# A change to a kernel

A Trainium2 kernel in Tile. Each change is traced through the code before it is run; then its result is given, and at the end why.

## The inputs

From the reference program:

~~~python
D_MODEL = 2048
BATCH = 1
SEQ = 256
DEPTH = 1
D_SSM = 1024
SSM_GROUP = 16
N_SSM_GROUPS = D_SSM // SSM_GROUP
SSM_STATE = 64
DT_MIN = 1e-3
DT_MAX = 1e-1
N_HEADS = 8
HEAD_DIM = 128
D_ATT = N_HEADS * HEAD_DIM
Q_BLOCK = 128
N_BRANCHES = 2
D_IN_PROJ = D_SSM + 3 * D_ATT + N_BRANCHES * D_MODEL
N_EXPERT_GROUPS = 4
EXPERTS_PER_GROUP = 8
N_EXPERTS = N_EXPERT_GROUPS * EXPERTS_PER_GROUP
TOP_K_IN_GROUP = 2
D_FF_EXPERT = 512
EPS = 1e-6
kernel_name = "hybrid_s5_stickbreaking_hmoe_block"
~~~

The reference program's inputs, by name, type and shape:

~~~text
x: float32 [1, 256, 2048]
attn_norm_g: float32 [1, 2048]
w_in: float32 [1, 2048, 8192]
lambda_re: float32 [1, 64, 64]
lambda_im: float32 [1, 64, 64]
log_dt: float32 [1, 64]
ssm_b_re: float32 [1, 64, 64, 16]
ssm_b_im: float32 [1, 64, 64, 16]
ssm_c_re: float32 [1, 64, 16, 64]
ssm_c_im: float32 [1, 64, 16, 64]
ssm_d: float32 [1, 1024]
w_glu: float32 [1, 1024, 1024]
q_norm_g: float32 [1, 128]
k_norm_g: float32 [1, 128]
w_branch_ssm: float32 [1, 1024, 2048]
w_branch_att: float32 [1, 1024, 2048]
w_out: float32 [1, 2048, 2048]
ffn_norm_g: float32 [1, 2048]
router_group_w: float32 [1, 2048, 4]
router_group_b: float32 [1, 4]
router_expert_w: float32 [1, 2048, 32]
router_expert_b: float32 [1, 32]
expert_w_gate: float32 [1, 32, 2048, 512]
expert_w_up: float32 [1, 32, 2048, 512]
expert_w_down: float32 [1, 32, 512, 2048]
~~~

## The kernel

This version passes the check below.

~~~python
import math
from contextlib import ExitStack
import concourse.bass as bass
import concourse.tile as tile
from concourse import mybir
from concourse._compat import with_exitstack
from concourse.masks import make_identity
F32 = mybir.dt.float32
F32R = mybir.dt.float32r
I32 = mybir.dt.int32
AF = mybir.ActivationFunctionType
OP = mybir.AluOpType
AX = mybir.AxisListType
PSUM = bass.MemoryType.PSUM
P = 128
T = 256
D = 2048
EPS = 1e-6
NE = 32
CAP = 32
BIG = 1.0e4
NEG = -1.0e30
MAGIC = 12582912.0
@with_exitstack
def hybrid_block(ctx, tc, A, out):
    nc = tc.nc
    vec, act, pe, sp, pool = nc.vector, nc.scalar, nc.tensor, nc.sync, nc.gpsimd
    U = [ctx.enter_context(tc.tile_pool(name=f"u{i}", bufs=1)) for i in range(10)]
    def unit(i, shape, dt, name):
        return U[i].tile(shape, dt, name=name, tag="u")
    def slot(h, shape, dt, name):
        return U[6].tile(shape, dt, name=name, tag=f"h{h}")
    cp = ctx.enter_context(tc.tile_pool(name="cp", bufs=1))
    wctx = ExitStack()
    wp = wctx.enter_context(tc.tile_pool(name="wp", bufs=3))
    pacc = ctx.enter_context(tc.tile_pool(name="pacc", bufs=4, space=PSUM))
    pbg = ctx.enter_context(tc.tile_pool(name="pbg", bufs=2, space=PSUM))
    ctx.enter_context(tc.manual_schedule())
    def acc_tile(name="acc"):
        return pacc.tile([P, 512], F32, name=name, tag="acc")
    def bg_tile(k):
        return pbg.tile([P, 512], F32, name="bg" + "ab"[k], tag="bg" + "ab"[k])
    blocks = []
    def add_block(src, nk, begin, mm, fin):
        blocks.append((src, nk, begin, mm, fin))
    subs = []
    raw_t, hl_t = {}, {}
    def dma(i):
        if i >= len(subs):
            return
        src, s = subs[i][:2]
        raw_t[i] = wp.tile([P, 2, 512], F32, name="raw", tag="raw")
        sp.dma_start(raw_t[i], src[:, 2 * s:2 * s + 2, :])
    def split(i):
        if i >= len(subs):
            return
        raw = raw_t.pop(i)
        h = wp.tile([P, 2, 512], F32R, name="wh", tag="wh")
        l = wp.tile([P, 2, 512], F32R, name="wl", tag="wl")
        act.copy(h, raw)
        vec.tensor_tensor(l, raw, h, op=OP.subtract)
        hl_t[i] = (h, l)
    xh = unit(0, [P, 16, T], F32R, "xh")
    xl = unit(1, [P, 16, T], F32R, "xl")
    xT = unit(4, [P, 16, T], F32, "xT")
    g1 = cp.tile([P, 16], F32, name="g1")
    small = cp.tile([P, 3, 32], F32, name="lamdt")
    dsk = cp.tile([P, 8], F32, name="dsk")
    qkg = cp.tile([P, 2], F32, name="qkg")
    g2 = cp.tile([P, 16], F32, name="g2")
    wrg = cp.tile([P, 16, 36], F32, name="wrg")
    rbias = cp.tile([P, 36], F32, name="rbias")
    ident = cp.tile([P, P], F32, name="ident")
    make_identity(nc, ident)
    ones = cp.tile([P, P], F32, name="ones")
    pool.memset(ones, 1.0)
    uge = cp.tile([P, P], F32, name="uge")
    pool.affine_select(out=uge, in_=ones, pattern=[[-1, P]], compare_op=OP.is_ge, fill=0.0,
                       base=0, channel_multiplier=1)
    ult = cp.tile([P, P], F32, name="ult")
    pool.affine_select(out=ult, in_=ones, pattern=[[1, P]], compare_op=OP.is_gt, fill=0.0,
                       base=0, channel_multiplier=-1)
    nmask = cp.tile([P, P], F32, name="nmask")
    pool.memset(nmask, 0.0)
    pool.affine_select(out=nmask, in_=nmask, pattern=[[1, P]], compare_op=OP.is_gt, fill=NEG,
                       base=0, channel_multiplier=-1)
    iota = cp.tile([P, 32], F32, name="iota")
    pool.iota(iota, pattern=[[1, 32]], base=0, channel_multiplier=0, allow_small_or_imprecise_dtypes=True)
    iotan = cp.tile([P, 32], F32, name="iotan")
    vec.tensor_scalar(iotan, iota, -BIG, None, op0=OP.add)
    desc = cp.tile([P, 8], F32, name="desc")
    vec.tensor_scalar(desc, iota[:, 0:8], -1.0, 8.0, op0=OP.mult, op1=OP.add)
    def rsqrt(y, v, t):
        act.activation(t, v, AF.Sqrt)
        vec.reciprocal(y, t)
        vec.tensor_tensor(t, y, y, op=OP.mult)
        vec.tensor_tensor(t, t, v, op=OP.mult)
        vec.tensor_scalar(t, t, -0.5, 1.5, op0=OP.mult, op1=OP.add)
        vec.tensor_tensor(y, y, t, op=OP.mult)
    rstd = cp.tile([P, 2], F32, name="rstd")
    rstdB = cp.tile([P, T], F32, name="rstdB")
    uy = unit(2, [P, 2, 8, T], F32, "uy")
    uT, yT = uy[:, 0], uy[:, 1]
    prog = {"step": 0}
    def b_orient(src, nk, lh, ll, fin, flag=None):
        st = {}
        def begin():
            if flag:
                need(flag)
            st["a"] = [acc_tile() for _ in range(2)]
        def mm(s, h, l):
            for kk in range(2):
                k = 2 * s + kk
                for t in range(2):
                    a = st["a"][t]
                    tt = slice(t * P, t * P + P)
                    pe.matmul(a, lh(k)[:, tt], h[:, kk], start=(k == 0), stop=False)
                    pe.matmul(a, lh(k)[:, tt], l[:, kk], start=False, stop=False)
                    pe.matmul(a, ll(k)[:, tt], h[:, kk], start=False, stop=(k == nk - 1))
        add_block(src, nk, begin, mm, lambda: fin(st["a"]))
    def a_orient(src, nk, rh, rl, fin, banks, flag=None):
        st = {}
        def begin():
            if flag:
                need(flag)
            st["a"] = banks()
        def mm(s, h, l):
            for kk in range(2):
                k = 2 * s + kk
                for m in range(4):
                    a = st["a"][m][:, 0:T]
                    mc = slice(m * P, m * P + P)
                    pe.matmul(a, h[:, kk, mc], rh(k), start=(k == 0), stop=False)
                    pe.matmul(a, h[:, kk, mc], rl(k), start=False, stop=False)
                    pe.matmul(a, l[:, kk, mc], rh(k), start=False, stop=(k == nk - 1))
        add_block(src, nk, begin, mm, lambda: fin(st["a"]))
    acc4 = lambda: [acc_tile() for _ in range(4)]
    bg4 = lambda: [bg_tile(0), bg_tile(0), bg_tile(1), bg_tile(1)]
    def u_fin(n):
        def f(a):
            for m in range(4):
                vec.tensor_tensor(uT[:, 4 * n + m, :], a[m][:, 0:T], rstdB, op=OP.mult)
            if n == 1:
                prog["u"] = True
        return f
    for n in range(2):
        a_orient(A["win"][n], 16, lambda k: xh[:, k], lambda k: xl[:, k], u_fin(n), bg4 if n == 0 else acc4)
    S = {}
    def qkv_fin(which, half):
        def f(a):
            if which == 0 and half == 0:
                S["vq"] = unit(9, [P, 4, 1024], F32, "vq")
                S["qk"] = unit(3, [P, 2, 2, 1024], F32, "qk")
            if which == 2 and half == 0:
                S["v"] = S["vq"][:, 0:2]
            for t in range(2):
                dst = (S["v"][:, t] if which == 2 else S["qk"][:, which, t])[:, 512 * half:512 * half + 512]
                act.activation(dst, a[t], AF.Copy, scale=rstd[:, t:t + 1])
            prog[("qkv", which, half)] = True
        return f
    for which in range(3):
        for half in range(2):
            b_orient(A["win"][2 + 2 * which + half], 16, lambda k: xh[:, k], lambda k: xl[:, k], qkv_fin(which, half))
    def gate_fin(which, n):
        def f(a):
            if n == 0:
                need("qkT" if which == 1 else "att")
                S["gate", which] = unit(3 if which == 1 else 4, [P, 2, D], F32, f"gate{which}")
            for t in range(2):
                act.activation(S["gate", which][:, t, 512 * n:512 * n + 512], a[t], AF.Sigmoid,
                               scale=rstd[:, t:t + 1])
        return f
    for n in range(4):
        b_orient(A["win"][12 + n], 16, lambda k: xh[:, k], lambda k: xl[:, k], gate_fin(1, n))
    YA = {}
    def att_fin(n):
        def f(a):
            c = slice(512 * n, 512 * n + 512)
            for t in range(2):
                g = S["gate", 1][:, t, c]
                vec.tensor_tensor(g, a[t], g, op=OP.mult)
        return f
    for n in range(4):
        b_orient(A["wba"][n], 8, lambda k: YA[k][0], lambda k: YA[k][1], att_fin(n), "att")
    for n in range(4):
        b_orient(A["win"][8 + n], 16, lambda k: xh[:, k], lambda k: xl[:, k], gate_fin(0, n))
    def glu_fin(n):
        def f(a):
            if n == 0:
                ys = unit(7, [P, 2, 8, T], F32R, "ys")
                S["ys"] = (ys[:, 0], ys[:, 1])
            for m in range(4):
                b = 4 * n + m
                act.activation(uT[:, b], a[m][:, 0:T], AF.Sigmoid)
                vec.tensor_tensor(uT[:, b], uT[:, b], yT[:, b], op=OP.mult)
                act.copy(S["ys"][0][:, b], uT[:, b])
                vec.tensor_tensor(S["ys"][1][:, b], uT[:, b], S["ys"][0][:, b], op=OP.subtract)
        return f
    for n in range(2):
        a_orient(A["wglu"][n], 8, lambda k: S["z"][0][:, k], lambda k: S["z"][1][:, k], glu_fin(n), acc4, "z")
    def ssm_fin(n):
        def f(a):
            c = slice(512 * n, 512 * n + 512)
            if n == 0:
                S["mh"] = unit(0, [P, 16, T], F32R, "mh")
                S["ml"] = unit(1, [P, 16, T], F32R, "ml")
            for t in range(2):
                g = S["gate", 0][:, t, c]
                m = S["gate", 1][:, t, c]
                vec.tensor_tensor(g, a[t], g, op=OP.mult)
                vec.tensor_tensor(m, m, g, op=OP.add)
            for t in range(2):
                later(1, lambda t=t: merge_tr(n, t))
        return f
    def merge_tr(n, t):
        ps = bg_tile(t)
        for i in range(4):
            k = 4 * n + i
            pe.transpose(ps[:, P * i:P * i + P], S["gate", 1][:, t, P * k:P * k + P], ident)
        tt = slice(P * t, P * t + P)
        pv = ps.rearrange("p (i c) -> p i c", i=4)
        act.copy(S["mh"][:, 4 * n:4 * n + 4, tt], pv)
        vec.tensor_tensor(S["ml"][:, 4 * n:4 * n + 4, tt], pv, S["mh"][:, 4 * n:4 * n + 4, tt], op=OP.subtract)
    for n in range(4):
        b_orient(A["wbs"][n], 8, lambda k: S["ys"][0][:, k], lambda k: S["ys"][1][:, k], ssm_fin(n))
    ssq = cp.tile([P, 2, 4], F32, name="ssq")
    def out_fin(n):
        def f(a):
            c = slice(512 * n, 512 * n + 512)
            x2 = S["x2"]
            if n == 0:
                xt2 = unit(2, [P, 4, 4, T], F32, "xt2")
                S["xt2"] = [xt2[:, i] for i in range(4)]
                S["lg"] = [bg_tile(1), bg_tile(1)]
            for t in range(2):
                vec.tensor_tensor(x2[:, t, c], x2[:, t, c], a[t], op=OP.add)
            for t in range(2):
                later(1, lambda t=t: x2_tr(n, t))
            for t in range(2):
                later(2, lambda t=t: route_mm(n, t))
        return f
    def x2_tr(n, t):
        ps = bg_tile(0)
        for i in range(4):
            k = 4 * n + i
            pe.transpose(ps[:, P * i:P * i + P], S["x2"][:, t, P * k:P * k + P], ident)
        act.copy(S["xt2"][n][:, :, P * t:P * t + P], ps.rearrange("p (i c) -> p i c", i=4))
        junk = slot(n, [P, 512], F32, "junk")
        act.activation(junk, S["x2"][:, t, 512 * n:512 * n + 512], AF.Square, accum_out=ssq[:, t, n:n + 1])
    def route_mm(n, t):
        for i in range(4):
            k = 4 * n + i
            pe.matmul(S["lg"][t][:, 0:36], S["xt2"][n][:, i, P * t:P * t + P], wrg[:, k], start=(k == 0), stop=(k == 15))
    for n in range(4):
        b_orient(A["wout"][n], 16, lambda k: S["mh"][:, k], lambda k: S["ml"][:, k], out_fin(n))
    for bi, (src, nk, begin, mm, fin) in enumerate(blocks):
        for s in range(nk // 2):
            subs.append((src, s, nk, begin, mm, fin))
    def x_prep(c):
        ks = slice(4 * c, 4 * c + 4)
        for k in range(4 * c, 4 * c + 4):
            vec.tensor_scalar(xT[:, k], xT[:, k], g1[:, k:k + 1], None, op0=OP.mult)
        act.copy(xh[:, ks], xT[:, ks])
        vec.tensor_tensor(xl[:, ks], xT[:, ks], xh[:, ks], op=OP.subtract)
    sp.dma_start(g1, A["g1"])
    sp.dma_start(xT[:, 0:4], A["xT"][:, 0:4])
    dma(0)
    dma(1)
    for c in range(1, 4):
        sp.dma_start(xT[:, 4 * c:4 * c + 4], A["xT"][:, 4 * c:4 * c + 4])
        if c == 1:
            dma(2)
    x_prep(0)
    split(0)
    dma(3)
    split(1)
    dma(4)
    BC = unit(8, [P, 8, 32, 16], F32, "BC")
    xtok = unit(3, [P, 2, D], F32, "xtok")
    def side_loads():
        pool.dma_start(small, A["lamdt"])
        pool.dma_start(BC[:, 0:4], A["bc"])
        for t in range(2):
            pool.dma_start(xtok[:, t], A["x"][t])
        pool.dma_start(dsk, A["ssm_d"])
        pool.dma_start(qkg, A["qkg"])
        pool.dma_start(g2, A["g2"])
        pool.dma_start(wrg, A["wr"])
        pool.dma_start(rbias, A["rb"])
    rtmp = cp.tile([P, 3, 2], F32, name="rtmp")
    def init_stats():
        side_loads()
        for _ in range(3):
            yield 0
        for t in range(2):
            act.activation(xtok[:, t], xtok[:, t], AF.Square, accum_out=rtmp[:, 0, t:t + 1])
        vec.tensor_scalar(rtmp[:, 1], rtmp[:, 0], 1.0 / D, EPS, op0=OP.mult, op1=OP.add)
        rsqrt(rstd, rtmp[:, 1], rtmp[:, 2])
        yield 2.0
        ps = bg_rst = acc_tile("rsb")
        for t in range(2):
            pe.transpose(ps[:, P * t:P * t + P], rstd[:, t:t + 1].to_broadcast([P, P]), ident)
        vec.tensor_copy(rstdB, ps[:, 0:T])
        yield 0.5
        vec.tensor_tensor(wrg, wrg, g2[:, :, None].to_broadcast([P, 16, 36]), op=OP.mult)
        vec.tensor_scalar(qkg[:, 0:1], qkg[:, 0:1], float(P) ** -0.5, None, op0=OP.mult)
        yield 0.8
    coef = [cp.tile([P, 2, 2, 16], F32, name=f"coef{h}") for h in range(2)]
    prod = [cp.tile([P, 2, 2, 16], F32, name=f"prod{h}") for h in range(2)]
    def ssm():
        sm = unit(7, [P, 40, 32], F32, "sm")
        smi = cp.tile([P, 32], I32, name="smi")
        cnt = [0]
        def new():
            cnt[0] += 1
            return sm[:, cnt[0] - 1]
        def tt(o, a, b, op):
            vec.tensor_tensor(o, a, b, op=op)
            return o
        def mul(a, b, o=None):
            return tt(new() if o is None else o, a, b, OP.mult)
        def dexp(x):
            xc, n, r, p = new(), new(), new(), new()
            vec.tensor_scalar(xc, x, -87.0, 88.0, op0=OP.max, op1=OP.min)
            vec.tensor_scalar(n, xc, 1.0 / math.log(2.0), MAGIC, op0=OP.mult, op1=OP.add)
            vec.tensor_scalar(n, n, -MAGIC, None, op0=OP.add)
            vec.scalar_tensor_tensor(r, n, -0.693359375, xc, op0=OP.mult, op1=OP.add)
            vec.scalar_tensor_tensor(r, n, 2.12194440e-4, r, op0=OP.mult, op1=OP.add)
            vec.tensor_scalar(p, r, 1.0 / 5040, None, op0=OP.mult)
            for c in (1.0 / 720, 1.0 / 120, 1.0 / 24, 1.0 / 6, 0.5, 1.0):
                vec.scalar_tensor_tensor(p, p, c, r, op0=OP.add, op1=OP.mult)
            vec.tensor_scalar(p, p, 1.0, None, op0=OP.add)
            vec.tensor_scalar(n, n, 127.0, 8388608.0, op0=OP.add, op1=OP.mult)
            vec.tensor_copy(smi, n)
            return mul(p, smi.bitcast(F32))
        lr, li, ldt = small[:, 0], small[:, 1], small[:, 2]
        dt = dexp(ldt)
        yield 2.5
        mag = dexp(mul(lr, dt))
        yield 2.5
        th, n, r, sn, sh = mul(li, dt), new(), new(), new(), new()
        vec.tensor_scalar(n, th, 1.0 / (2 * math.pi), MAGIC, op0=OP.mult, op1=OP.add)
        vec.tensor_scalar(n, n, -MAGIC, None, op0=OP.add)
        vec.scalar_tensor_tensor(r, n, -6.28125, th, op0=OP.mult, op1=OP.add)
        vec.scalar_tensor_tensor(r, n, -(2 * math.pi - 6.28125), r, op0=OP.mult, op1=OP.add)
        vec.tensor_scalar(r, r, 3.1415925, -3.1415925, op0=OP.min, op1=OP.max)
        act.activation(sn, r, AF.Sin)
        act.activation(sh, r, AF.Sin, scale=0.5)
        cs = mul(sh, sh)
        vec.tensor_scalar(cs, cs, -2.0, 1.0, op0=OP.mult, op1=OP.add)
        ar, ai = mul(mag, cs), mul(mag, sn)
        yield 2.5
        den, t = mul(lr, lr), mul(li, li)
        tt(den, den, t, OP.add)
        vec.reciprocal(den, den)
        nr = new()
        vec.tensor_scalar(nr, ar, -1.0, None, op0=OP.add)
        cr, ci, t2 = mul(nr, lr), mul(ai, lr), new()
        tt(cr, cr, mul(ai, li, t), OP.add)
        tt(ci, ci, mul(nr, li, t2), OP.subtract)
        mul(cr, den, cr)
        mul(ci, den, ci)
        a2r, a2i = mul(ar, ar), mul(ar, ai)
        tt(a2r, a2r, mul(ai, ai, t), OP.subtract)
        vec.tensor_scalar(a2i, a2i, 2.0, None, op0=OP.mult)
        for h in range(2):
            hs = slice(16 * h, 16 * h + 16)
            vec.tensor_copy(coef[h][:, 0, 0], a2r[:, hs])
            vec.tensor_copy(coef[h][:, 0, 1], a2i[:, hs])
            vec.tensor_scalar(coef[h][:, 1, 0], a2i[:, hs], -1.0, None, op0=OP.mult)
            vec.tensor_copy(coef[h][:, 1, 1], a2r[:, hs])
        yield 3.5
        def bc(a):
            return a[:, :, None].to_broadcast([P, 32, 16])
        bre, bim, t1, t2 = (BC[:, 4 + i] for i in range(4))
        BBD = unit(9, [P, 4, 32, 32], F32, "BBD")
        CBD = unit(5, [P, 4, 32, 32], F32, "CBD")
        pool.memset(BBD.rearrange("p a b c -> p (a b c)"), 0.0)
        pool.memset(CBD.rearrange("p a b c -> p (a b c)"), 0.0)
        def diag(X, s, g):
            return X[64 * g:64 * g + 64, s, :, 16 * g:16 * g + 16]
        def part(a, g):
            return a[64 * g:64 * g + 64]
        Br, Bi, Cr, Ci = (BC[:, i] for i in range(4))
        tt(t1, Br, bc(cr), OP.mult)
        tt(t2, Bi, bc(ci), OP.mult)
        tt(bre, t1, t2, OP.subtract)
        yield 1.8
        tt(t1, Bi, bc(cr), OP.mult)
        tt(t2, Br, bc(ci), OP.mult)
        tt(bim, t1, t2, OP.add)
        for g in range(2):
            act.copy(diag(BBD, 0, g), part(bre, g))
            act.copy(diag(BBD, 1, g), part(bim, g))
        yield 1.8
        for (s, x0, x1, op) in ((2, bre, bim, OP.subtract), (3, bim, bre, OP.add)):
            tt(t1, x0, bc(ar), OP.mult)
            tt(t2, x1, bc(ai), OP.mult)
            for g in range(2):
                tt(diag(BBD, s, g), part(t1, g), part(t2, g), op)
            yield 2.4
        for g in range(2):
            act.copy(diag(CBD, 0, g), part(Cr, g))
            act.mul(diag(CBD, 1, g), part(Ci, g), -1.0)
        tt(t1, Cr, bc(ar), OP.mult)
        tt(t2, Ci, bc(ai), OP.mult)
        for g in range(2):
            tt(diag(CBD, 2, g), part(t1, g), part(t2, g), OP.subtract)
        yield 2.4
        tt(t1, Cr, bc(ai), OP.mult)
        tt(t2, Ci, bc(ar), OP.mult)
        for g in range(2):
            vec.scalar_tensor_tensor(diag(CBD, 3, g), part(t1, g), -1.0, part(t2, g), op0=OP.mult, op1=OP.subtract)
        yield 2.4
        yield 0
        BT = unit(4, [P, 8, 4, P], F32, "BT")
        for b in range(8):
            ps = bg_tile(1)
            for s in range(4):
                pe.transpose(ps[:, P * s:P * s + P], BBD[:, s, 4 * b:4 * b + 4, :].rearrange("p a c -> p (a c)"), ident)
            act.copy(BT[:, b], ps.rearrange("p (s c) -> p s c", s=4))
            yield 0.7
        CB = cp.tile([P, 8, 32], F32, name="CB")
        ps = bg_tile(1)
        for b in range(8):
            for j in range(4):
                for s in range(2):
                    pe.matmul(ps[32 * j:32 * j + 32, 32 * b:32 * b + 32], BBD[:, s, 4 * b + j], CBD[:, s, 4 * b + j],
                              start=(s == 0), stop=(s == 1), tile_position=(0, 32 * j))
            if b % 4 == 3:
                yield 1.0
        act.copy(CB, ps[:, 0:T].rearrange("p (b c) -> p b c", b=8))
        while "u" not in prog:
            yield 0
        yield 0
        Vs = [unit(7 + h, [P, P, 2, 16], F32, f"Vs{h}") for h in range(2)]
        for b in range(8):
            tiles = [bg_tile(0), bg_tile(0), bg_tile(1), bg_tile(1)]
            for ri in range(2):
                for (s, par) in ((2 + ri, 0), (ri, 1)):
                    for j in range(4):
                        js = slice(32 * j, 32 * j + 32)
                        pe.matmul(tiles[j][:, P * ri:P * ri + P], BT[js, b, s], uT[js, b, par::2],
                                  start=(par == 0), stop=(par == 1), tile_position=(32 * j, 0))
            for j in range(4):
                src = tiles[j][:, 0:T].rearrange("p (r c) -> p c r", r=2)
                dst = Vs[b // 4][:, :, :, 4 * (b % 4) + j]
                act.copy(dst, src)
            yield 0
        for c in range(1, P):
            for h in range(2):
                X = Vs[h]
                vec.tensor_tensor(prod[h], X[:, c - 1][:, :, None, :].to_broadcast([P, 2, 2, 16]), coef[h], op=OP.mult)
            for h in range(2):
                vec.tensor_tensor(Vs[h][:, c], Vs[h][:, c], prod[h][:, 0], op=OP.add)
            for h in range(2):
                vec.tensor_tensor(Vs[h][:, c], Vs[h][:, c], prod[h][:, 1], op=OP.add)
            yield 0.69
        yield 0
        for b in range(8):
            ps = bg_tile(0)
            X = Vs[b // 4]
            for par in (1, 0):
                for si in range(3 if par == 0 else 2):
                    for j in range(4):
                        js = slice(32 * j, 32 * j + 32)
                        i = 4 * (b % 4) + j
                        if par == 1:
                            pe.matmul(ps[js, P:2 * P], CBD[:, si, 4 * b + j], X[:, :, si, i],
                                      start=(si == 0), stop=(si == 1), tile_position=(0, 32 * j))
                        elif si == 0:
                            pe.matmul(ps[js, 0:P], CB[js, b], uT[js, b, 0::2], start=True, stop=False,
                                      tile_position=(32 * j, 32 * j))
                        else:
                            pe.matmul(ps[js, 1:P], CBD[:, 1 + si, 4 * b + j], X[:, 0:P - 1, si - 1, i],
                                      start=False, stop=(si == 2), tile_position=(0, 32 * j))
            pt = lambda a: a.rearrange("p (c t) -> p t c", t=2)
            vec.scalar_tensor_tensor(pt(yT[:, b]), pt(uT[:, b]), dsk[:, b:b + 1],
                                     ps[:, 0:T].rearrange("p (t c) -> p t c", t=2), op0=OP.mult, op1=OP.add)
            yield 0.4
        prog["y"] = True
        zz = unit(5, [P, 2, 8, T], F32R, "zz")
        S["z"] = (zz[:, 0], zz[:, 1])
        c0 = math.sqrt(2.0 / math.pi) * 0.044715
        for b in range(0, 8, 2):
            y, w = yT[:, b:b + 2], uT[:, b:b + 2]
            act.activation(w, y, AF.Square)
            vec.scalar_tensor_tensor(w, w, 1.0 / 0.044715, y, op0=OP.add, op1=OP.mult)
            act.activation(w, w, AF.Tanh, scale=c0)
            vec.tensor_scalar(y, y, 0.5, None, op0=OP.mult)
            vec.scalar_tensor_tensor(y, w, 1.0, y, op0=OP.add, op1=OP.mult)
            act.copy(S["z"][0][:, b:b + 2], y)
            vec.tensor_tensor(S["z"][1][:, b:b + 2], y, S["z"][0][:, b:b + 2], op=OP.subtract)
            yield 2.0
        prog["z"] = True
    hst = cp.tile([P, 3, 2, 2, 8], F32, name="hst")
    def attention():
        while ("qkv", 1, 1) not in prog:
            yield 0
        yield 0
        qk = S["qk"]
        for a in range(2):
            for t in range(2):
                sq = S["vq"][:, 2 + t].rearrange("p (h d) -> p h d", h=8)
                act.activation(S["vq"][:, 2 + t], qk[:, a, t], AF.Square)
                vec.tensor_reduce(hst[:, 0, a, t], sq, axis=AX.X, op=OP.add)
                yield 1.1
        vec.tensor_scalar(hst[:, 0], hst[:, 0], 1.0 / P, EPS, op0=OP.mult, op1=OP.add)
        rsqrt(hst[:, 1], hst[:, 0], hst[:, 2])
        yield 1.5
        yield 0
        for a in range(2):
            for t in range(2):
                q3 = qk[:, a, t].rearrange("p (h d) -> p h d", h=8)
                vec.tensor_tensor(q3, q3, hst[:, 1, a, t][:, :, None].to_broadcast([P, 8, P]), op=OP.mult)
                yield 1.1
        yield 0
        QT = [slot(h, [P, 2, T], F32, f"qkT{h}") for h in range(8)]
        for h in range(8):
            ps = bg_tile(1)
            for a in range(2):
                for t in range(2):
                    pe.transpose(ps[:, T * a + P * t:T * a + P * t + P], qk[:, a, t, P * h:P * h + P], ident)
            for a in range(2):
                act.activation(QT[h][:, a], ps[:, T * a:T * a + T], AF.Copy, scale=qkg[:, a:a + 1])
            yield 0.6
        prog["qkT"] = True
        while ("qkv", 2, 1) not in prog:
            yield 0
        v = S["v"]
        AT = unit(4, [P, 3, 2, 512], F32, "AT")
        for h0 in range(0, 8, 2):
            z, e, s = AT[:, 0], AT[:, 1, :, 0:384], AT[:, 2, :, 0:384]
            for i in range(2):
                h = h0 + i
                ps = bg_tile(1)
                pe.matmul(ps[:, 0:T], QT[h][:, 1, 0:P], QT[h][:, 0], start=True, stop=True)
                pe.matmul(ps[:, T:T + P], QT[h][:, 1, P:T], QT[h][:, 0, P:T], start=True, stop=True)
                act.copy(z[:, i, P:T], ps[:, P:T])
                vec.tensor_tensor(z[:, i].rearrange("p (a b) -> p a b", a=2)[:, :, 0:P],
                                  ps.rearrange("p (a b) -> p a b", a=2)[:, :, 0:P],
                                  nmask[:, None, :].to_broadcast([P, 2, P]), op=OP.add)
                yield 0.5
            zz = z[:, :, 0:384]
            act.activation(e, zz, AF.Abs)
            act.activation(e, e, AF.Exp, scale=-1.0)
            act.activation(e, e, AF.Ln, bias=1.0)
            yield 0.8
            vec.scalar_tensor_tensor(s, zz, 0.0, e, op0=OP.max, op1=OP.add)
            yield 1.0
            yield 0
            for i in range(2):
                ps = bg_tile(0)
                pe.matmul(ps[:, 0:T], uge, s[:, i, 0:T], start=True, stop=False)
                pe.matmul(ps[:, P:T], ones, s[:, i, T:384], start=False, stop=True)
                pe.matmul(ps[:, T:384], uge, s[:, i, T:384], start=True, stop=True)
                vec.tensor_tensor(zz[:, i], zz[:, i], ps[:, 0:384], op=OP.subtract)
                yield 0.6
            act.activation(e, zz, AF.Exp)
            yield 0
            yield 0
            ps = bg_tile(1)
            for i in range(2):
                h = h0 + i
                vs = slice(P * h, P * h + P)
                pe.matmul(ps[:, T * i:T * i + T], v[:, 0, vs], e[:, i, 0:T], start=True, stop=False)
                pe.matmul(ps[:, T * i + P:T * i + T], v[:, 1, vs], e[:, i, T:384], start=False, stop=True)
            for i in range(2):
                h = h0 + i
                y = slot(h, [P, 2, T], F32R, f"ya{h}")
                act.copy(y[:, 0], ps[:, T * i:T * i + T])
                vec.tensor_tensor(y[:, 1], ps[:, T * i:T * i + T], y[:, 0], op=OP.subtract)
                YA[h] = (y[:, 0], y[:, 1])
            yield 0.8
        prog["att"] = True
    ring = [U[i] for i in (8, 5, 7, 4, 3, 1)]
    pieces = [(e, i) for e in range(NE) for i in range(6)]
    ptile = {}
    nextp = [0]
    def load_piece():
        n = nextp[0]
        if n >= len(pieces):
            return
        e, i = pieces[n]
        tl = ring[n % len(ring)].tile([P, 4, 1024], F32, name="ew", tag="u")
        if i < 4:
            sp.dma_start(tl, A["wgu"][e][:, 4 * i:4 * i + 4, :])
        else:
            sp.dma_start(tl, A["wd"][e][:, 4 * (i - 4):4 * (i - 4) + 4, :])
        ptile[e, i] = tl
        nextp[0] += 1
    gens = [init_stats(), attention(), ssm()]
    pend = []
    def later(d, f):
        pend.append((prog["step"] + d, f))
    def run_pend():
        k = 0
        while k < len(pend):
            if pend[k][0] <= prog["step"]:
                pend.pop(k)[1]()
            else:
                k += 1
    def need(flag):
        while flag not in prog:
            assert gens
            for g in list(gens):
                if next(g, None) is None:
                    gens.remove(g)
    credit = 0.0
    nsub = len(subs)
    first_out = nsub - 32
    for i in range(nsub):
        prog["step"] = i
        src, s, nk, begin, mm, fin = subs[i]
        if i in (1, 3, 5):
            x_prep((i + 1) // 2)
        split(i + 2)
        dma(i + 5)
        if s == 0:
            begin()
        h, l = hl_t.pop(i)
        mm(s, h, l)
        run_pend()
        if s == nk // 2 - 1:
            fin()
        credit = min(credit + 1.45, 1.45)
        for g in list(gens):
            while credit > 0:
                c = next(g, None)
                if c is None:
                    gens.remove(g)
                    break
                if c == 0:
                    break
                credit -= c
        if i == first_out - 24:
            S["x2"] = unit(9, [P, 2, D], F32, "x2")
            for t in range(2):
                sp.dma_start(S["x2"][:, t], A["x"][t])
        if i >= first_out + 2 and i % 5 == 0 and nextp[0] < 5:
            load_piece()
    while pend:
        prog["step"] += 1
        run_pend()
    x2 = S["x2"]
    wctx.close()
    rt = ctx.enter_context(tc.tile_pool(name="rt", bufs=1, reuse_waits="tile"))
    w2 = ctx.enter_context(tc.tile_pool(name="w2", bufs=1, reuse_waits="tile"))
    ring.append(w2)
    r2 = cp.tile([P, 4, 2], F32, name="r2")
    vec.tensor_reduce(r2[:, 0], ssq, axis=AX.X, op=OP.add)
    vec.tensor_scalar(r2[:, 1], r2[:, 0], 1.0 / D, EPS, op0=OP.mult, op1=OP.add)
    rsqrt(r2[:, 2], r2[:, 1], r2[:, 3])
    rs2 = r2[:, 2]
    lg = rt.tile([P, 2, 36], F32, name="lgs")
    for t in range(2):
        vec.scalar_tensor_tensor(lg[:, t], S["lg"][t][:, 0:36], rs2[:, t:t + 1], rbias, op0=OP.mult, op1=OP.add)
    R1 = rt.tile([P, 12, 2], F32, name="R1")
    R4 = rt.tile([P, 3, 2, 4], F32, name="R4")
    R8 = rt.tile([P, 6, 2, 8], F32, name="R8")
    R32 = rt.tile([P, 5, 2, 4, 8], F32, name="R32")
    def bcl(a, n):
        return a[:, :, None].to_broadcast([P, 2, n])
    def first_max(oh, x, m, tmp, one, n):
        vec.tensor_reduce(m, x, axis=AX.X, op=OP.max)
        vec.tensor_tensor(tmp, x, bcl(m, n), op=OP.is_equal)
        vec.tensor_tensor(tmp, tmp, desc[:, None, 8 - n:8].to_broadcast([P, 2, n]), op=OP.mult)
        vec.tensor_reduce(one, tmp, axis=AX.X, op=OP.max)
        vec.tensor_tensor(oh, tmp, bcl(one, n), op=OP.is_equal)
    gl = lg[:, :, 0:4]
    oh_g = R4[:, 0]
    first_max(oh_g, gl, R1[:, 0], R4[:, 1], R1[:, 1], 4)
    vec.tensor_tensor(R4[:, 2], gl, bcl(R1[:, 0], 4), op=OP.subtract)
    act.activation(R4[:, 2], R4[:, 2], AF.Exp)
    el4 = lg[:, :, 4:36].rearrange("p t (g e) -> p t g e", g=4)
    ohb = oh_g[:, :, :, None].to_broadcast([P, 2, 4, 8])
    vec.tensor_tensor(R32[:, 0], el4, ohb, op=OP.mult)
    el = R8[:, 0]
    vec.tensor_reduce(el, R32[:, 0].rearrange("p t g e -> p t e g"), axis=AX.X, op=OP.add)
    oh1, oh2 = R8[:, 1], R8[:, 2]
    first_max(oh1, el, R1[:, 2], R8[:, 3], R1[:, 3], 8)
    vec.scalar_tensor_tensor(el, oh1, NEG, el, op0=OP.mult, op1=OP.add)
    first_max(oh2, el, R1[:, 4], R8[:, 3], R1[:, 5], 8)
    vec.tensor_tensor(R8[:, 4], oh1, oh2, op=OP.add)
    vec.tensor_tensor(R32[:, 1], ohb, R8[:, 4][:, :, None, :].to_broadcast([P, 2, 4, 8]), op=OP.mult)
    vec.tensor_tensor(R1[:, 6], R1[:, 4], R1[:, 2], op=OP.subtract)
    act.activation(R1[:, 6], R1[:, 6], AF.Exp)
    M = R32[:, 1].rearrange("p t g e -> p t (g e)")
    rk = bg_tile(1)
    pe.matmul(rk[:, 0:32], ult, M[:, 0], start=True, stop=True)
    pe.matmul(rk[:, 32:64], ult, M[:, 1], start=True, stop=False)
    pe.matmul(rk[:, 32:64], ones, M[:, 0], start=False, stop=True)
    pe.matmul(rk[:, 64:96], ones, M[:, 0], start=True, stop=False)
    pe.matmul(rk[:, 64:96], ones, M[:, 1], start=False, stop=True)
    vec.tensor_reduce(R1[:, 7], R4[:, 2], axis=AX.X, op=OP.add)
    vec.tensor_reduce(R1[:, 8], R4[:, 2], axis=AX.X, op=OP.max)
    vec.tensor_scalar(R1[:, 9], R1[:, 6], 1.0, None, op0=OP.add)
    vec.tensor_tensor(R1[:, 9], R1[:, 9], R1[:, 7], op=OP.mult)
    vec.reciprocal(R1[:, 9], R1[:, 9])
    vec.tensor_tensor(R1[:, 9], R1[:, 9], R1[:, 8], op=OP.mult)
    vec.tensor_tensor(R1[:, 10], R1[:, 9], R1[:, 6], op=OP.mult)
    vec.tensor_tensor(oh1, oh1, bcl(R1[:, 9], 8), op=OP.mult)
    vec.tensor_tensor(oh2, oh2, bcl(R1[:, 10], 8), op=OP.mult)
    vec.tensor_tensor(R8[:, 5], oh1, oh2, op=OP.add)
    vec.tensor_tensor(R32[:, 2], ohb, R8[:, 5][:, :, None, :].to_broadcast([P, 2, 4, 8]), op=OP.mult)
    G = R32[:, 2].rearrange("p t g e -> p t (g e)")
    rank = rk[:, 0:64].rearrange("p (t e) -> p t e", t=2)
    slotv = R32[:, 3].rearrange("p t g e -> p t (g e)")
    vec.scalar_tensor_tensor(slotv, M, -BIG, rank, op0=OP.mult, op1=OP.add)
    Go = R32[:, 4].rearrange("p t g e -> p t (g e)")
    vec.scalar_tensor_tensor(Go, rank, float(CAP), G, op0=OP.is_ge, op1=OP.mult)
    OV = rt.tile([P, 3, 32], F32, name="OV")
    vec.tensor_scalar(OV[:, 0], rk[:, 64:96], float(CAP), None, op0=OP.is_gt)
    vec.tensor_copy(OV[:, 1], OV[:, 0])
    sh = 1
    while sh < 32:
        vec.tensor_copy(OV[:, 2], OV[:, 1])
        vec.tensor_tensor(OV[:, 1, sh:], OV[:, 2, sh:], OV[:, 2, :32 - sh], op=OP.add)
        sh *= 2
    ovn = rt.tile([P, 1], F32, name="ovn")
    vec.tensor_copy(ovn, OV[:, 1, 31:32])
    vec.tensor_tensor(OV[:, 1], OV[:, 1], OV[:, 0], op=OP.mult)
    OL = rt.tile([1, 32, 32], F32, name="OL")
    one_row = lambda a: a[0:1, None, :].to_broadcast([1, 32, 32])
    io1 = rt.tile([1, 32], F32, name="io1")
    vec.tensor_scalar(io1, iota[0:1], 1.0, None, op0=OP.add)
    vec.tensor_tensor(OL, one_row(OV[:, 1]), io1[:, :, None].to_broadcast([1, 32, 32]), op=OP.is_equal)
    vec.tensor_tensor(OL, OL, one_row(iota), op=OP.mult)
    olf = rt.tile([1, 33], F32, name="olf")
    vec.tensor_reduce(olf[:, 1:33], OL, axis=AX.X, op=OP.add)
    vec.tensor_copy(olf[:, 0:1], ovn[0:1])
    oli = rt.tile([1, 33], I32, name="oli")
    vec.tensor_copy(oli, olf)
    accv = unit(0, [P, 2, D], F32, "accv")
    XB = unit(2, [P, 2, 16, P], F32, "XB")
    XE = [None, None]
    SC = [None, None]
    def gather(q):
        EQ = slot(0, [P, 2, 4, 32], F32, "EQ")
        SL = slot(1, [P, 2, P], F32, "SL")
        es = slice(4 * q, 4 * q + 4)
        vec.tensor_tensor(EQ, slotv[:, :, es][:, :, :, None].to_broadcast([P, 2, 4, 32]),
                          iotan[:, None, None, :].to_broadcast([P, 2, 4, 32]), op=OP.is_equal)
        EQf = EQ.rearrange("p t e c -> p t (e c)")
        for t in range(2):
            vec.tensor_scalar(SL[:, t], EQf[:, t], rs2[:, t:t + 1], None, op0=OP.mult)
        vec.tensor_tensor(EQ, EQ, G[:, :, es][:, :, :, None].to_broadcast([P, 2, 4, 32]), op=OP.mult)
        X = XB[:, q % 2]
        for k4 in range(4):
            ps = bg_tile(0)
            for i in range(4):
                k = 4 * k4 + i
                for t in range(2):
                    pe.matmul(ps[:, P * i:P * i + P], x2[:, t, P * k:P * k + P], SL[:, t], start=(t == 0), stop=(t == 1))
            vec.tensor_tensor(X[:, 4 * k4:4 * k4 + 4], ps.rearrange("p (i c) -> p i c", i=4),
                              g2[:, 4 * k4:4 * k4 + 4, None].to_broadcast([P, 4, P]), op=OP.mult)
        ps = bg_tile(1)
        for t in range(2):
            pe.transpose(ps[:, P * t:P * t + P], EQf[:, t], ident)
        sc = slot(2 + q % 2, [P, T], F32, "sc")
        act.copy(sc, ps[:, 0:T])
        XE[q % 2], SC[q % 2] = X, sc
    Y4 = [None]
    def expert(e):
        q, i = divmod(e, 4)
        X = XE[q % 2]
        gu = acc_tile()
        for k in range(16):
            w = ptile[e, k // 4]
            for j in range(4):
                pe.matmul(gu[32 * j:32 * j + 32, 0:T], X[:, k, 32 * i:32 * i + 32], w[:, k % 4, T * j:T * j + T],
                          start=(k == 0), stop=(k == 15), tile_position=(0, 32 * j))
            if k % 4 == 3:
                load_piece()
        sg = slot(4 + e % 2, [P, P], F32, "sg")
        act.activation(sg, gu[:, 0:P], AF.Silu)
        vec.tensor_tensor(sg, sg, gu[:, P:T], op=OP.mult)
        ht = bg_tile(1)
        pe.transpose(ht[:, 0:P], sg, ident)
        hT = slot(6 + e % 2, [P, P], F32, "hT")
        act.copy(hT, ht[:, 0:P])
        dn = acc_tile()
        for j in range(4):
            w = ptile[e, 4 + j // 2].rearrange("p a b -> p (a b)").rearrange("p (j c) -> p j c", j=2)
            for c in range(4):
                pe.matmul(dn[32 * c:32 * c + 32, :], hT[:, 32 * j:32 * j + 32], w[:, j % 2, 512 * c:512 * c + 512],
                          start=(j == 0), stop=(j == 3), tile_position=(0, 32 * c))
            if j % 2 == 1:
                load_piece()
        if i == 0:
            Y4[0] = rt.tile([P, D], F32, name="Y4")
        for c in range(4):
            dst, srcp = Y4[0][32 * i:32 * i + 32, 512 * c:512 * c + 512], dn[32 * c:32 * c + 32, :]
            if c % 2:
                vec.tensor_copy(dst, srcp)
            else:
                act.copy(dst, srcp)
    def scatter(q):
        for t in range(2):
            for n in range(4):
                ps = acc_tile()
                pe.matmul(ps, SC[q % 2][:, P * t:P * t + P], Y4[0][:, 512 * n:512 * n + 512], start=True, stop=True)
                c = slice(512 * n, 512 * n + 512)
                vec.tensor_tensor(accv[:, t, c], (x2 if q == 0 else accv)[:, t, c], ps, op=OP.add)
    while nextp[0] < len(ring):
        load_piece()
    gather(0)
    for e in range(NE):
        expert(e)
        if e % 4 == 2 and e < NE - 4:
            gather(e // 4 + 1)
        if e % 4 == 3:
            scatter(e // 4)
    XO = unit(3, [P, 16, T], F32, "XO")
    WO = [unit(u, [P, 4, 1024], F32, f"WO{u}") for u in (4, 5, 7, 2)]
    hO = unit(8, [P, 2, 512], F32, "hO")
    hOT = unit(1, [P, 4, T], F32, "hOT")
    novr = nc.values_load(oli[0:1, 0:1], min_val=0, max_val=15)
    with tc.For_i(0, novr) as it:
        er = nc.values_load(oli[0:1, bass.ds(it + 1, 1)], min_val=0, max_val=NE - 1)
        gp = [acc_tile() for _ in range(4)]
        for k4 in range(4):
            sp.dma_start(WO[k4], A["wgu"][bass.ds(er, 1), :, 4 * k4:4 * k4 + 4, :].rearrange("a p k c -> p (a k) c"))
            for t in range(2):
                ps = bg_tile(0)
                for i in range(4):
                    k = 4 * k4 + i
                    pe.transpose(ps[:, P * i:P * i + P], x2[:, t, P * k:P * k + P], ident)
                vec.tensor_tensor(XO[:, 4 * k4:4 * k4 + 4, P * t:P * t + P], ps.rearrange("p (i c) -> p i c", i=4),
                                  g2[:, 4 * k4:4 * k4 + 4, None].to_broadcast([P, 4, P]), op=OP.mult)
            for i in range(4):
                k = 4 * k4 + i
                for t in range(2):
                    for hf in range(2):
                        pe.matmul(gp[2 * t + hf], XO[:, k, P * t:P * t + P], WO[k4][:, i, 512 * hf:512 * hf + 512],
                                  start=(k == 0), stop=(k == 15))
        for t in range(2):
            for hf in range(2):
                g4 = gp[2 * t + hf].rearrange("p (j s c) -> p j s c", j=2, s=2)
                h4 = hO[:, t, T * hf:T * hf + T].rearrange("p (j c) -> p j c", j=2)
                act.activation(h4, g4[:, :, 0], AF.Silu, scale=rs2[:, t:t + 1])
                vec.scalar_tensor_tensor(h4, g4[:, :, 1], rs2[:, t:t + 1], h4, op0=OP.mult, op1=OP.mult)
            ps = bg_tile(1)
            for j in range(4):
                pe.transpose(ps[:, P * j:P * j + P], hO[:, t, P * j:P * j + P], ident)
            vec.tensor_copy(hOT[:, :, P * t:P * t + P], ps.rearrange("p (j c) -> p j c", j=4))
        for j2 in range(2):
            sp.dma_start(WO[j2], A["wd"][bass.ds(er, 1), :, 4 * j2:4 * j2 + 4, :].rearrange("a p k c -> p (a k) c"))
        for t in range(2):
            for n in range(4):
                ps = acc_tile()
                for j in range(4):
                    w = WO[j // 2].rearrange("p a b -> p (a b)").rearrange("p (j c) -> p j c", j=2)
                    pe.matmul(ps, hOT[:, j, P * t:P * t + P], w[:, j % 2, 512 * n:512 * n + 512],
                              start=(j == 0), stop=(j == 3))
                c = slice(512 * n, 512 * n + 512)
                vec.scalar_tensor_tensor(accv[:, t, c], ps, Go[:, t, bass.ds(er, 1)], accv[:, t, c],
                                         op0=OP.mult, op1=OP.add)
    for t in range(2):
        sp.dma_start(out[t], accv[:, t])
def _layout(inputs):
    import numpy as np
    g = {k: np.asarray(v) for k, v in inputs.items()}
    c = np.ascontiguousarray
    def tiles(w):
        k, n = w.shape
        return c(w.reshape(k // P, P, n // 512, 512).transpose(2, 1, 0, 3))
    def pair(a):
        return a.reshape(32, 2, 64, -1).transpose(1, 2, 0, 3).reshape(P, 32, -1)
    x = g["x"].reshape(T, D)
    out = {
        "x": c(x.reshape(2, P, D)),
        "xT": c(x.T.reshape(16, P, T).transpose(1, 0, 2)),
        "g1": c(g["attn_norm_g"].reshape(16, P).T),
        "win": tiles(g["w_in"][0]),
        "lamdt": c(np.stack([pair(g["lambda_re"][0])[..., 0], pair(g["lambda_im"][0])[..., 0],
                             pair(np.repeat(g["log_dt"][0][:, None], 64, 1))[..., 0]], 1)),
        "bc": c(np.stack([pair(g["ssm_b_re"][0]), pair(g["ssm_b_im"][0]),
                          pair(g["ssm_c_re"][0].transpose(0, 2, 1)), pair(g["ssm_c_im"][0].transpose(0, 2, 1))], 1)),
        "ssm_d": c(g["ssm_d"].reshape(8, P).T),
        "qkg": c(np.stack([g["q_norm_g"][0], g["k_norm_g"][0]], 1)),
        "wglu": tiles(g["w_glu"][0]),
        "wbs": tiles(g["w_branch_ssm"][0]),
        "wba": tiles(g["w_branch_att"][0]),
        "wout": tiles(g["w_out"][0]),
        "g2": c(g["ffn_norm_g"].reshape(16, P).T),
        "wr": c(np.concatenate([g["router_group_w"][0], g["router_expert_w"][0]], 1).reshape(16, P, 36).transpose(1, 0, 2)),
        "rb": c(np.broadcast_to(np.concatenate([g["router_group_b"][0], g["router_expert_b"][0]])[None], (P, 36))),
        "wgu": c(np.stack([g["expert_w_gate"][0].reshape(NE, 16, P, 4, P), g["expert_w_up"][0].reshape(NE, 16, P, 4, P)], 4)
                 .transpose(0, 2, 1, 3, 4, 5).reshape(NE, P, 16, 1024)),
        "wd": c(g["expert_w_down"][0].reshape(NE, 4, P, D).transpose(0, 2, 1, 3).reshape(NE, P, 8, 1024)),
    }
    return out
def kernel(**inputs):
    import concourse.bacc as _bacc
    import concourse.tile as _tile
    from concourse.bass_utils import run_bass_kernel_spmd as _run
    arrays = _layout(inputs)
    nc = _bacc.Bacc("TRN2", target_bir_lowering=False, num_devices=1)
    aps = {n: nc.dram_tensor(n, a.shape, mybir.dt.from_np(a.dtype), kind="ExternalInput").ap() for n, a in arrays.items()}
    out = nc.dram_tensor("out", (2, P, D), F32, kind="ExternalOutput").ap()
    with _tile.TileContext(nc) as tc:
        hybrid_block(tc, aps, out)
    r = _run(nc, [arrays], core_ids=[0])
    return r.results[0]["out"].reshape(1, T, D)
~~~

## The check

Each version is built for the chip and then run in the instruction-level simulator with its race detector on. The run must end, and the outputs must be finite and agree with the reference within bounds. A version can fail by a data race, a semaphore race, a deadlock, NaN or inf, wrong values, a read of memory that it has not written, or a refusal by the build. The simulator fills memory that was never written with NaN and refuses most reads of bytes that still belong to an earlier tile. Tile gives a tile its slot at its first write; tiles of one tag take their slots in the order in which the code first writes them, while other ready work may be reordered; a deadlock over slots is found when the kernel is built.

## Change 1, to the kernel above

~~~diff
--- before.py
+++ after.py
@@ -21,10 +21,44 @@
 BIG = 1.0e4
 NEG = -1.0e30
 MAGIC = 12582912.0
+class Meter:
+    def __init__(self, eng, load, key):
+        self.eng, self.load, self.key = eng, load, key
+    def __getattr__(self, name):
+        f = getattr(self.eng, name)
+        def call(out, *args, **kw):
+            n = 1
+            for d in out.shape[1:]:
+                n *= d
+            if self.key == "vec":
+                fast = name in ("tensor_scalar", "tensor_copy")
+                size = n
+                if name == "tensor_reduce":
+                    size = 1
+                    for d in args[0].shape[1:]:
+                        size *= d
+                t = 0.065 + size * (0.00055 if fast else 0.00105)
+            elif self.key == "act":
+                t = 0.1 + n * 0.00085
+            elif name == "transpose":
+                t = 0.11
+            elif args[1].dtype == F32R:
+                t = max(n, 256) / 2400.0
+            else:
+                t = 4 * n / 2400.0 * (out.shape[0] / 128.0)
+                if out.shape[0] == P and n <= 256:
+                    t += 0.107
+            self.load[self.key] += t
+            return f(out, *args, **kw)
+        return call
 @with_exitstack
 def hybrid_block(ctx, tc, A, out):
     nc = tc.nc
-    vec, act, pe, sp, pool = nc.vector, nc.scalar, nc.tensor, nc.sync, nc.gpsimd
+    load = {"vec": 0.0, "act": 0.0, "pe": 0.0}
+    vec = Meter(nc.vector, load, "vec")
+    act = Meter(nc.scalar, load, "act")
+    pe = Meter(nc.tensor, load, "pe")
+    sp, pool = nc.sync, nc.gpsimd
     U = [ctx.enter_context(tc.tile_pool(name=f"u{i}", bufs=1)) for i in range(10)]
     def unit(i, shape, dt, name):
         return U[i].tile(shape, dt, name=name, tag="u")
@@ -278,29 +312,34 @@
     BC = unit(8, [P, 8, 32, 16], F32, "BC")
     xtok = unit(3, [P, 2, D], F32, "xtok")
     def side_loads():
-        pool.dma_start(small, A["lamdt"])
         pool.dma_start(BC[:, 0:4], A["bc"])
-        for t in range(2):
-            pool.dma_start(xtok[:, t], A["x"][t])
         pool.dma_start(dsk, A["ssm_d"])
         pool.dma_start(qkg, A["qkg"])
         pool.dma_start(g2, A["g2"])
         pool.dma_start(wrg, A["wr"])
         pool.dma_start(rbias, A["rb"])
+        prog["side"] = True
     rtmp = cp.tile([P, 3, 2], F32, name="rtmp")
     def init_stats():
+        pool.dma_start(small, A["lamdt"])
+        pool.dma_start(xtok[:, 0], A["x"][0])
+        yield 0
+        yield 0
+        pool.dma_start(xtok[:, 1], A["x"][1])
+        yield 0
+        yield 0
         side_loads()
-        for _ in range(3):
-            yield 0
+        yield 0
         for t in range(2):
             act.activation(xtok[:, t], xtok[:, t], AF.Square, accum_out=rtmp[:, 0, t:t + 1])
         vec.tensor_scalar(rtmp[:, 1], rtmp[:, 0], 1.0 / D, EPS, op0=OP.mult, op1=OP.add)
         rsqrt(rstd, rtmp[:, 1], rtmp[:, 2])
         yield 2.0
-        ps = bg_rst = acc_tile("rsb")
+        ps = acc_tile()
         for t in range(2):
             pe.transpose(ps[:, P * t:P * t + P], rstd[:, t:t + 1].to_broadcast([P, P]), ident)
         vec.tensor_copy(rstdB, ps[:, 0:T])
+        prog["rsb"] = True
         yield 0.5
         vec.tensor_tensor(wrg, wrg, g2[:, :, None].to_broadcast([P, 16, 36]), op=OP.mult)
         vec.tensor_scalar(qkg[:, 0:1], qkg[:, 0:1], float(P) ** -0.5, None, op0=OP.mult)
@@ -381,6 +420,8 @@
             return X[64 * g:64 * g + 64, s, :, 16 * g:16 * g + 16]
         def part(a, g):
             return a[64 * g:64 * g + 64]
+        while "side" not in prog:
+            yield 0
         Br, Bi, Cr, Ci = (BC[:, i] for i in range(4))
         tt(t1, Br, bc(cr), OP.mult)
         tt(t2, Bi, bc(ci), OP.mult)
@@ -606,12 +647,15 @@
             for g in list(gens):
                 if next(g, None) is None:
                     gens.remove(g)
-    credit = 0.0
+    SLACK = 2.0
+    load["vec"] = load["act"] = load["pe"] = 0.0
     nsub = len(subs)
     first_out = nsub - 32
     for i in range(nsub):
         prog["step"] = i
         src, s, nk, begin, mm, fin = subs[i]
+        if i == 7:
+            need("rsb")
         if i in (1, 3, 5):
             x_prep((i + 1) // 2)
         split(i + 2)
@@ -623,16 +667,18 @@
         run_pend()
         if s == nk // 2 - 1:
             fin()
-        credit = min(credit + 1.45, 1.45)
-        for g in list(gens):
-            while credit > 0:
-                c = next(g, None)
-                if c is None:
-                    gens.remove(g)
-                    break
-                if c == 0:
-                    break
-                credit -= c
+        idle = set()
+        while len(idle) < len(gens):
+            g = next(g for g in gens if g not in idle)
+            if load["vec"] > load["pe"] + SLACK or load["act"] > load["pe"] + SLACK:
+                break
+            c = next(g, None)
+            if c is None:
+                gens.remove(g)
+            elif c == 0:
+                idle.add(g)
+        load["vec"] = max(load["vec"], load["pe"] - SLACK)
+        load["act"] = max(load["act"], load["pe"] - SLACK)
         if i == first_out - 24:
             S["x2"] = unit(9, [P, 2, D], F32, "x2")
             for t in range(2):
~~~

### Trace

1. Hunks in order.
 - `Meter` wraps an engine, adds an estimated time to `load[key]`, then forwards the call.
 - `vec`, `act` and `pe` become Meters. `sp` and `pool` stay raw.
 - `init_stats` takes over the `lamdt` and `xtok` loads. `side_loads` runs after four zero yields and sets `"side"`.
 - The `"rsb"` PSUM tile becomes `acc_tile()`, same tag, and sets `"rsb"`.
 - `ssm` waits for `"side"` before reading `BC`.
 - `need("rsb")` is added at i == 7.
 - The credit loop becomes a loop driven by `load`. It changes the interleaving under `manual_schedule`, and with it the place in the code of first writes in `u3`, `u4`, `u5`, `u6`, `u7`, `u8`, `u9`, `acc`, `bga` and `bgb`.

2. Does the wrapper break any call? `call(out, *args, **kw)` takes a positional output. Every `vec`, `act` and `pe` call passes one. `out=` appears only on `pool`. `tensor_reduce` always has its input as `args[0]`. `matmul` has its moving operand as `args[1]`, always a slice (`h[:, kk]`, `rh(k)`, `wrg[:, k]`, `SL[:, t]`). Transposes branch off before `args[1].dtype`. The instruction is forwarded unchanged, so `tile_position` and `accum_out` survive. Outputs are tiles or slices with fixed shapes; the register-indexed `Go` is an input. `make_identity(nc, ident)` and `values_load` use `nc`.

3. Who writes `small` before `ssm` reads it? `gens = [init_stats(), attention(), ssm()]`. At i=0, loads are near zero, so init runs first and issues `pool.dma_start(small, ...)`; ssm follows in the same pass. The read follows the write in program order and Tile adds the wait.

4. Who writes `BC[:, 0:4]`, `dsk`, `g2`, `wrg` and `qkg`? All come from `side_loads`. ssm's first read of `BC` follows `while "side" not in prog`. `wrg`/`qkg` are scaled by init later, `g2` is read there, and `dsk` is read in the y phase. Each read comes after the load.

5. Trace of i=0..6. Each sub adds 2.56 to pe (24×256/2400). A split adds 1.14 to vec, an x_prep 1.96.
 - i=0: vec 1.14; ssm runs 1.47, 1.56 and 0.92, giving 5.09 > 4.56, break.
 - i=1: 8.20 > 7.12, nothing runs.
 - i=2: 9.34 < 9.68; init reaches its second zero yield and ssm runs the coef part, giving 11.67.
 - i=3, 4, 5, 6: 14.77, 15.91, 19.02, 20.16 against 12.24, 14.80, 17.36, 19.92. Nothing runs.

 So init has not computed `rstdB` by i=7.

6. Is `rstdB` written before `u_fin(0)`? `need("rsb")` at i=7 precedes `fin()`. Rounds: (1) xtok[1]; (2) zero; (3) side_loads; (4) statistics; (5) transposes, copy, flag. `rstdB` is written before the multiply. The temporary tile takes one of four `acc` slots while block 0 sits in bg banks, and block 1 takes `acc` only at i=8.

7. `need` drives ssm without regard to load. Can it reach `bg_tile(1)` while block 0 holds both `bga` and both `bgb` slots? That would put a transpose ahead of the block's remaining matmuls, waiting for a release behind it: a deadlock. Rounds 1 and 2 give ssm the memsets and zeros at the `"side"` gate. Round 3 gives `bre`, round 4 `bim`, round 5 BBD section 2. BBD section 3, two CBD parts and a zero yield still lie before BT. The gate closes this, and it would do so even if the i=6 comparison fell the other way.

8. `unit(9)` holds BBD, and `qkv_fin(0, 0)` creates `vq` there at i=23 (blocks 0–7, 8–15, 16–23), but `vq` is first written only after `("qkv", 1, 1)`, i=47. If the BBD reads came later in the code, Scalar would wait on BBD's release while PE and the BT copies sat behind it. Does ssm finish CB by then? After i=7: vec 29.26, pe 20.70.
 - i=8..11: the gap shrinks 1.42 a step; at i=11, 33.83 > 32.94.
 - i=12: 34.97 < 35.50, init scales `wrg`, giving 35.70, break.
 - i=13: init ends; ssm runs BBD section 3, giving 39.25.
 - i=14: 40.39 < 40.62, the CBD copies and section 2, giving 42.80.
 - i=15, 16: overloaded; `"u"` is set at 15.
 - i=17: 47.55 < 48.30, CBD section 3, giving 49.96.
 - i=18: 51.10 > 50.86, nothing.
 - i=19: the zero yield.
 - i=20: vec 53.4 against pe 54.0. Eight BT rounds add 0.54 to act and 0.44 to pe each, CB follows, then ssm stops at the zero after `"u"`.

 The last BBD read is at i=20, well before `vq` is first written. If the i=14 comparison failed, the chain would slip by about one or two steps. It holds.

9. BT in `unit(4)`: xT's last read is `x_prep(3)` at i=5, before BT's first write. BT is read in the eight Vs rounds, i=21..28 (pe gains about 5.1 a round, so neither load breaks the loop). AT takes `u4` only after `("qkv", 2, 1)`, i=63. Closed by a wide distance.

10. Vs in `u7` and `u8` replace `sm` and `BC`, whose last reads are earlier in ssm itself. Each Vs round takes two `bga` and two `bgb` tiles and copies all of them before yielding. The CB tile alone spans a yield, at i=20, when attention is still idle. Attention's PSUM tiles are consumed before each yield.

11. Middle and late trips. The scan costs about 0.66 of vec per column, 127 columns, from about i=29. Whatever remains is forced by `need("att")` at i=96 and `need("z")` at i=144, before glu's accumulators are taken. `gate_fin(1, 0)` at i=71 calls `need("qkT")` before writing `u3`; generators then use only bg banks, so the held `acc` tiles do not block them. `gate0` in `u4` has `need("att")`. `x2` takes `u9` at i=144, after attention. `ys` takes `u7` after z, when Vs is dead. The `lg` pair in `bgb` comes at i=175, after all generators with bg use.

12. Can the new loop spin or lose a generator? Each pass adds to `idle`, removes one from `gens`, or adds work to a finite generator. A removed generator was never in `idle`, so `next(g for ...)` always finds one while the condition holds. init comes first in the list, so `qkg` is scaled (i=12) before attention reads it, and `wrg` before `route_mm`.

13. Weighing. Arithmetic is unchanged; only order and pacing moved. PSUM groups are the same and each generator's group opens and closes without a foreign `start` in its bank. The riskiest new access is the `vq` write over BBD, closed by the CB matmuls having been issued at i=20; next is ssm's bg use during `need("rsb")`, closed by `while "side" not in prog`. What remains is error in the hand-computed loads. The forecast is a pass, with a slot deadlock as the likeliest alternative.

Verdict before the run: it passes the check (chance of passing: 85 in 100).

### Result

The version passed the check.

## Why change 1 passed

A near version deadlocked:

~~~text
DeadlockException: Deadlock detected!
Tile raw_711 (needed by I-712, InstDMACopy from kernel.py::87) is waiting for a slot of tag 'raw' (without tag= or offset=, a tile's tag is its name) of pool 'wp' (bufs=3); all of that tag's slots are held by raw_596, raw_636, raw_666.
Tile rsb_701 (needed by I-702, InstMatmult from kernel.py::52) is waiting for a slot of tag 'acc' of pool 'pacc' (bufs=4); all of that tag's slots are held by acc_519, acc_520, acc_521, acc_522.
[cut]
~~~

From that version to this one:

~~~diff
--- before.py
+++ after.py
@@ -319,4 +319,5 @@
         pool.dma_start(wrg, A["wr"])
         pool.dma_start(rbias, A["rb"])
+        prog["side"] = True
     rtmp = cp.tile([P, 3, 2], F32, name="rtmp")
     def init_stats():
@@ -335,8 +336,9 @@
         rsqrt(rstd, rtmp[:, 1], rtmp[:, 2])
         yield 2.0
-        ps = bg_rst = acc_tile("rsb")
+        ps = acc_tile()
         for t in range(2):
             pe.transpose(ps[:, P * t:P * t + P], rstd[:, t:t + 1].to_broadcast([P, P]), ident)
         vec.tensor_copy(rstdB, ps[:, 0:T])
+        prog["rsb"] = True
         yield 0.5
         vec.tensor_tensor(wrg, wrg, g2[:, :, None].to_broadcast([P, 16, 36]), op=OP.mult)
@@ -419,4 +421,6 @@
         def part(a, g):
             return a[64 * g:64 * g + 64]
+        while "side" not in prog:
+            yield 0
         Br, Bi, Cr, Ci = (BC[:, i] for i in range(4))
         tt(t1, Br, bc(cr), OP.mult)
@@ -651,4 +655,6 @@
         prog["step"] = i
         src, s, nk, begin, mm, fin = subs[i]
+        if i == 7:
+            need("rsb")
         if i in (1, 3, 5):
             x_prep((i + 1) // 2)
~~~

The weakest place is the PSUM tile from which `rstdB` is copied. `init_stats` takes an `acc` slot for it, and that tag has four. Block 1 uses `acc4` and takes all four at i=8; only `u_fin(1)` at i=15 reads them out. The load test leaves the statistics unrun through i=6.

`if i == 7: need("rsb")` forces the transposes and the copy to `rstdB` into the code while block 0 holds only `bga` and `bgb` tiles, and before `u_fin(0)` reads `rstdB`.

The near version lacks that call. Its message shows the result: `rsb_701`, needed by a matmul-type instruction, waits for `acc` slots held by `acc_519` to `acc_522`, likely block 1's four accumulators. By the code, the transposes stand on the PE queue ahead of block 1's remaining matmuls, so the reads that release the slots never come. `raw_711` is likely backed up behind this, since the next split's subtract stands on the Vector queue behind the copy to `rstdB`, which waits for the transposes. Tile found it while building, so there was no program.

The rule comes from the code and the message: a tile must not need a slot whose release stands behind it in queue order. In the near version `u_fin(0)` also stands before any write of `rstdB`; no run shows what that would do. The new name `acc_tile()` changes only the label, the tag being `acc` in both.

On a chip. No chip run of this version is shown, and a pass in the simulator leaves that open.

The trace in hindsight. The forecast was right. Step 6 decided it: "block 1 takes `acc` only at i=8", with step 5 showing that the load test had left the statistics unrun through i=6. Recounting the loads gives the trace's values: 2.56 per sub, 20.16 against 19.92 at i=6, 29.26 and 20.70 after i=7, CB at i=20.

Step 8 has a false side remark: "the chain would slip by about one or two steps". If i=14 failed, the part would run at i=15 (42.87 < 43.18), totals would rejoin at 45.28, and CB would stay at i=20. Steps 7 and 13 also credit the `"side"` gate with keeping `ssm` off the bg banks during `need("rsb")`. Without the gate the five rounds would reach only the first CBD part, still short of BT, so the number of rounds closes that case and the gate only widens the margin.

Step 13 names the `vq` write first; the near run shows the `acc` slot was the place that broke. The pass settles the builder's slot doubts of steps 7, 8 and 10.

To carry over. When a change lets estimated load decide when background work is emitted, find each tile that this work takes from a tag shared with the main blocks, and check that it falls, by a forced point if need be, either before a block that takes all slots of the tag or after that block's slots have been read out, and before the first reader of its result.
